# A change to a kernel

A Trainium2 kernel in raw Bass. Each change is traced through the code before it is run; then its result is given, and at the end why.

## The inputs

From the reference program:

~~~python
D_MODEL = 2048
BATCH = 1
SEQ = 512
DEPTH = 1
CHUNK = 64
N_PREV_CHUNKS = 8
BAND = N_PREV_CHUNKS + 1
REL_CLIP = 128
A_HEADS = 8
A_HEAD_DIM = 128
A_WIDTH = A_HEADS * A_HEAD_DIM
LRU_WIDTH = 512
LRU_BLOCKS = 8
LRU_BLOCK_DIM = LRU_WIDTH // LRU_BLOCKS
CONV_WIDTH = 4
LRU_C = 8.0
N_MEM = 256
C_HEADS = 4
C_HEAD_DIM = 128
C_WIDTH = C_HEADS * C_HEAD_DIM
MIX_WIDTH = A_WIDTH + LRU_WIDTH + C_WIDTH
IN_WIDTH = 3 * A_WIDTH + 2 * LRU_WIDTH + C_WIDTH
N_BRANCHES = 3
PEER_HEADS = 8
N_KEYS = 128
N_EXPERTS = N_KEYS * N_KEYS
PEER_QDIM = 256
PEER_HALF = PEER_QDIM // 2
PEER_TOPK = 16
TOK_BLOCK = 128
EPS = 1e-6
NEG = -1e30
kernel_name = "hybrid_chunk_attn_rglru_memxattn_peer"
~~~

The reference program's inputs, by name, type and shape:

~~~text
x: float32 [1, 512, 2048]
mem: float32 [1, 256, 2048]
norm1_g: float32 [2048]
w_in: float32 [2048, 4608]
attn_q_norm_g: float32 [128]
attn_k_norm_g: float32 [128]
rel_bias: float32 [8, 257]
conv_w: float32 [4, 512]
conv_b: float32 [512]
lru_wa: float32 [8, 64, 64]
lru_ba: float32 [512]
lru_wx: float32 [8, 64, 64]
lru_bx: float32 [512]
lru_lambda: float32 [512]
mem_norm_g: float32 [2048]
w_mem_kv: float32 [2048, 1024]
xq_norm_g: float32 [128]
xk_norm_g: float32 [128]
w_gate: float32 [2048, 6144]
b_gate: float32 [6144]
w_branch: float32 [2048, 2048]
w_o: float32 [2048, 2048]
norm2_g: float32 [2048]
w_peer_q: float32 [2048, 2048]
peer_keys: float32 [8, 2, 128, 128]
peer_u: float32 [16384, 2048]
peer_v: float32 [16384, 2048]
~~~

## The kernel

This version passes the check below. Parts that the changes do not touch are left out, as marked.

~~~python
from contextlib import ExitStack
import concourse.bass as bass
import numpy as np
from concourse import mybir
F32 = mybir.dt.float32
U32 = mybir.dt.uint32
F32R = mybir.dt.float32r
ALU = mybir.AluOpType
ACT = mybir.ActivationFunctionType
AX_X = mybir.AxisListType.X
P = 128
D = 2048
KC = D // P
S = 512
# ... lines 15 to 18 left out
HA = 8
HC = 4
DH = 128
LC = 4
# ... lines 23 to 25 left out
EXT = 3 * P
PH = 8
NKEYS = 128
# ... lines 29 to 38 stand in the diff
NEG = -1e30
LOWEST = -3.0e38
SCALE = float(DH) ** -0.5
# ... lines 42 to 54 left out
S_QC = T_QC - T_LRU
S_MIX = T_MIX - T_LRU
S_WO = T_WO - T_LRU
LAG = 4
R_U1 = 3 * PH
R_TAB = R_U1 + JG
R_V = R_TAB + 2 * JG
# ... lines 62 to 70 stand in the diff
NH = HA + HC
ORDER = (0, 2, 1, 3)
FILLS = 4 * (HC + LC)
def fills():
    before, behind, n = [[] for _ in range(NH)], [[] for _ in range(NH)], 2
# ... lines 76 to 85 left out
class Steps:
    def __init__(self, eng, sem):
        self.eng, self.sem, self.start, self.n, self.turn, self.per = eng, sem, 0, 0, None, 0
    def loop(self, turn, per, first=0):
        self.start, self.n, self.turn, self.per = self.start + self.n - first * per, 0, turn, per
    def end(self, turns):
        assert self.n == self.per, (self.n, self.per)
        self.start, self.n, self.turn = self.start + turns * self.per, 0, None
# ... lines 94 to 97 left out
    def wait(self, n=None):
        n = self.start + (self.n if n is None else n)
        self.eng.wait_ge(self.sem, n if self.turn is None else self.turn * self.per + n)
def hybrid_block(nc, x_t, mem_t, g1, g2, gmem, head_g, w_memk, w_memv, w_qk, w_lru_in, w_v, rel_rev,
                 lru_w, lru_vec, w_mix, b_gate, w_o, w_pq, keys, w_exp, u_rows, v_rows, out_t):
    ctx = ExitStack()
    with ctx:
        def sb(name, shape, dt=F32):
            return ctx.enter_context(nc.sbuf_tensor(name, shape, dt))
        def sem(name):
            return ctx.enter_context(nc.semaphore(name))
        ones = sb("ones", [P, P])
        ident = sb("ident", [P, P])
# ... lines 111 to 122 left out
        QM, KV, QC, GL, XL = 0, 4096, 12288, 14336, 16384
        MK, MV, TZ, Z = 18448, 19472, 20496, 22544
        base = -(-nc.sbuf_base // 64) * 64
        def place(name, kib, dims, dt=F32):
            return nc.alloc_sbuf_tensor_at(name, [P, *dims], dt, offset=base + int(kib * 1024))
        xT = place("xT", 0, [KC, S])
# ... lines 129 to 133 left out
        norm_hi = place("norm_hi", 0, [KC, S], F32R)
        norm_lo = place("norm_lo", 32, [KC, S], F32R)
        mix_hi = [place("mix_hi_a", 160, [12, S], F32R), place("mix_hi_b", 190.25, [4, S], F32R)]
        mix_lo = [place("mix_lo_a", 96, [HA, S], F32R), place("mix_lo_b", 152, [LC, S], F32R),
                  place("mix_lo_c", 144, [HC, S], F32R)]
        w_hi = [place(f"w_hi{i}", 80 + 16 * i, [16, P], F32R) for i in range(2)]
# ... lines 140 to 153 stand in the diff
        rst = [place(f"rst{i}", 199.5 + 0.375 * i, [3, TB]) for i in range(2)]
        g_idx = place("g_idx", 200.5, [PAIRS], U32)
        g_w = place("g_w", 201, [PAIRS])
# ... lines 157 to 162 stand in the diff
            v = arena[:, offset:offset + n]
            if len(dims) == 1:
                return v
            names = "abcd"[:len(dims)]
            return v.rearrange(f"p ({' '.join(names)}) -> p {' '.join(names)}", **dict(zip(names[1:], dims[1:])))
# ... lines 168 to 212 left out
        fv = at(MK + 704, TT, TOPK)
        ires = at(MK + 768, TT, TOPK)
        jres = at(MK + 832, TT, TOPK)
        cand = at(Z, TT, TOPK, TOPK)
        pick = at(Z + 1024, 2, TT * TOPK, TOPK)
        route = at(TZ, 3, TT, PH, TOPK)
# ... lines 219 to 225 stand in the diff
        cross_ps = [bank[0][:, 0:MEM], bank[1][:, 0:MEM], bank[2][:, 0:MEM], bank[2][:, MEM:]]
        fill_ps = [bank[3][:, :], bank[7][:, :]]
        rel_dram = nc.dram_tensor("rel_ext", [P, HA, EXT], F32)
        table_dram = nc.dram_tensor("tables", [NTB, P, NKEYS * TB], F32).ap()
        gel_dram = nc.dram_tensor("gelus", [NKEYS, P, ND], F32).ap()
# ... lines 231 to 280 left out
        g_shift, g_exp, route_ok, route_tr, route_copied = (
            sem("g_shift"), sem("g_exp"), sem("route_ok"), sem("route_tr"), sem("route_copied"))
# ... lines 283 to 288 stand in the diff
        tab_mm, tab_copied = sem("tab_mm"), sem("tab_copied")
        tab_out = [sem(f"tab_out{i}") for i in range(2)]
        gel_out = [sem(f"gel_out{i}") for i in range(2)]
        wg_in, act_raw = [sem(f"wg_in{i}") for i in range(2)], [sem(f"act_raw{i}") for i in range(2)]
        u_gelu, act_part, act_ok, y_added = sem("u_gelu"), sem("act_part"), sem("act_ok"), sem("y_added")
# ... lines 294 to 306 left out
        def _(sync):
# ... lines 308 to 312 left out
            def row(w, n):
# ... lines 314 to 317 left out
            for q in range(4):
                sync.dma_start(xT[:, 4 * q:4 * q + 4, :], x_t[:, 4 * q:4 * q + 4, :]).then_inc(x_in[q], 16)
# ... lines 320 to 343 left out
            for q in range(4):
                sync.dma_start(xT[:, 4 * q:4 * q + 4, :], x_t[:, 4 * q:4 * q + 4, :]).then_inc(x_back, 16)
# ... lines 346 to 365 left out
            def store_gelu(e, b):
                sync.wait_ge(u_gelu, e + 1)
                sync.dma_start(gel_dram[bass.ds(e, 1)].rearrange("a p n -> p (a n)"), gel[b][:, :]).then_inc(gel_out[b], 16)
# ... lines 369 to 395 left out
            def store_table(block, b):
                sync.wait_ge(tab_copied, 8 * block + 8)
# ... lines 398 to 405 left out
            for block in range(NTB):
                table_block(block // 2, block % 2, block == 0)
            def load_weights(g, a):
                sync.dma_start(wg[a], table_dram[:, :, bass.ds(JG * TB * g, JG * TB)].rearrange("t p n -> p t n")
                               ).then_inc(wg_in[a], 16)
# ... lines 411 to 417 stand in the diff
            load_expert(n + 3, 1)
            for b in range(2):
                sync.wait_ge(tab_out[b], 16 * (NTB // 2))
            load_weights(0, 0)
            load_gelus(0, 0)
            for n in range(R_TAB + NTB + 1, R_V):
                store_gelu(n - E_R - 1, (n + 1) % 2)
                load_expert(n + 3, (n + 1) % 2)
            with sync.Fori(0, NG - LAG) as g:
                for q in range(2 * JG):
# ... lines 428 to 432 left out
                    if q == 2:
                        sync.wait_ge(act_ok, JG * g + JG)
# ... lines 435 to 441 left out
            for k in range(LAG):
                for q in range(JG):
# ... lines 444 to 449 left out
                    if k < LAG - 1 and q == 0:
                        sync.wait_ge(act_ok, JG * (NG - LAG + k + 1))
                        sync.wait_ge(tile_done, T_PQ + n)
                        load_weights(NG - LAG + k + 1, (k + 1) % 2)
                    if k < LAG - 1 and q == 1:
                        load_gelus(NG - LAG + k + 1, (k + 1) % 2)
            for b in range(4):
# ... lines 457 to 463 stand in the diff
        def _(pool):
            nc.gpsimd.memset(ident[:, :], 0.0).then_inc(pool_step, 1)
# ... lines 466 to 468 left out
            pool.affine_select(out=ident[:, :], in_=ident[:, :], compare_op=ALU.not_equal, fill=1.0, base=0,
# ... lines 470 to 472 left out
            def low_part(slot, number):
                for q in range(4):
                    part = slice(4 * q, 4 * q + 4)
                    pool.wait_ge(quarter_hi, 4 * number + q + 1)
                    nc.gpsimd.tensor_tensor(p_lo[:, part, :], ring[slot][:, part, :], p_hi[:, part, :].bitcast(F32),
                                            ALU.subtract).then_inc(quarter_lo, 1)
# ... lines 479 to 494 left out
            def fill_low(i):
                number, q = S_QC + 1 + i // 4, i % 4
                part = slice(4 * q, 4 * q + 4)
                pool.wait_ge(quarter_hi, 4 * number + q + 1)
                nc.gpsimd.tensor_tensor(p_lo[:, part, :], ring[number % 2][:, part, :], p_hi[:, part, :].bitcast(F32),
                                        ALU.subtract).then_inc(quarter_lo, 1)
# ... lines 501 to 537 left out
            def add_square(c):
# ... lines 539 to 541 left out
                nc.gpsimd.tensor_tensor(sqx, xk, xk, ALU.mult).then_inc(x2_sq, 1)
                pool.wait_ge(x2_sq, c + 1)
                nc.gpsimd.tensor_tensor(sumsq, sumsq, sqx, ALU.add).then_inc(x2_sum, 1)
# ... lines 545 to 550 left out
            def low(n, b):
                pool.wait_ge(split_hi, n + 1)
                nc.gpsimd.tensor_tensor(w_lo[b][:, :, :], ring[b][:, :, :], w_hi[b][:, :, :].bitcast(F32),
                                        ALU.subtract).then_inc(split_lo, 1)
            pool.wait_ge(split_lo, 3)
            low(3, 1)
            with pool.Fori(2, R_DVE // 2) as t:
# ... lines 558 to 583 stand in the diff
                return nc.scalar.activation(out, in_, func, **kw)
            for dst, src in ((vecs[:, 0:KC], g1), (vecs[:, KC:2 * KC], g2), (vecs[:, 2 * KC:], gmem),
                             (hgain[:, :], head_g), (bgate[:, :], b_gate), (lvec[:, :, :], lru_vec)):
                act_e.dma_start(dst, src).then_inc(vec_in, 16)
# ... lines 588 to 599 left out
            for q in range(4):
                act_e.wait_ge(x_in[q], 16)
                f(xsq[:, 4 * q:4 * q + 4, :], xT[:, 4 * q:4 * q + 4, :], ACT.Square).then_inc(x_sq, 1)
            def head_root(n, width, number):
                act_e.wait_ge(head_ss, number)
# ... lines 605 to 626 left out
            def high_part(slot, number, tiles, used, quarters=range(4)):
                act_e.wait_ge(pair_in[slot], 16 * tiles)
                for q in quarters:
                    if q < 3:
                        act_e.wait_ge(part_used, 3 * number + q - 2)
                    else:
                        act_e.wait_ge(tile_done, used)
                    part = slice(4 * q, 4 * q + 4)
                    f(p_hi[:, part, :], ring[slot][:, part, :]).then_inc(quarter_hi, 1)
# ... lines 636 to 694 left out
            def exps(h):
                e = h % 2
                for i in range(TT):
                    if h < HA:
                        q = ORDER[i]
                        act_e.wait_ge(at_a.shifted, TT * h + i + 1)
                        f(band_s(e, q), band_s(e, q), ACT.Exp, bias=nmax[:, e, q:q + 1],
                          accum_out=ssum[:, e, q:q + 1]).then_inc(at_a.exped, 1)
                    else:
                        act_e.wait_ge(at_c.shifted, TT * (h - HA) + (i + 1 if i < 2 else TT))
                        f(cross_s(e, i), cross_ps[i], ACT.Exp, bias=nmax[:, e, i:i + 1], scale=SCALE,
                          accum_out=ssum[:, e, i:i + 1]).then_inc(at_c.exped, 1)
# ... lines 707 to 719 left out
            def fill_high(i):
                number, k = S_QC + 1 + i // 4, i // 4
# ... lines 722 to 783 left out
            for c in range(KC):
                act_e.wait_ge(h2_made, c + 1)
                f(h_hi[:, c, :], h2[c % 2]).then_inc(h2_hi, 1)
# ... lines 787 to 790 left out
            def gelu(e, n, b, first=False):
# ... lines 792 to 794 left out
                f(gel[b][:, :], bank[BANK_U[b]][:, 0:ND], ACT.Gelu_apprx_tanh).then_inc(u_gelu, 1)
# ... lines 796 to 804 left out
            def third_high(q):
                part = slice(4 * q, 4 * q + 4)
                f(w_hi[0][:, part, :], ring[0][:, part, :]).then_inc(third_hi if q < 3 else split_hi, 1)
# ... lines 808 to 833 left out
            for j in range(JG):
# ... lines 835 to 837 left out
                if j == TOK_AFTER:
                    act_e.wait_ge(tok_mm, 1)
                    for b in range(4):
                        f(h_tok[:, 4 * b:4 * b + 4, :], bank[4 + b][:, :].rearrange("p (a n) -> p a n", a=4)).then_inc(tok_copied, 1)
                if j == EXP_AFTER:
                    act_e.wait_ge(g_shift, 1)
                    gv = route[:, 2, :, :, :].rearrange("p m h k -> p (m h k)")
                    f(gv, gv, ACT.Exp).then_inc(g_exp, 1)
# ... lines 846 to 852 stand in the diff
                    gelu(n - E_R - 1, n - 1, (b + 1) % 2)
                    high_ahead(n - 1, (b + 1) % 2)
                    act_e.wait_ge(tab_out[b], 16 * t)
                elif b:
                    gelu(n - E_R - 1, n - 1, 0)
                    high_ahead(n - 1, 0)
                for q in range(8):
                    act_e.wait_ge(tab_mm, 16 * t + 8 * b + q + 1)
                    f(wt[b][:, :, 4 * q:4 * q + 4].rearrange("p j t -> p t j"),
                      bank[4 + q % 4][:, :].rearrange("p (t j) -> p t j", t=4)).then_inc(tab_copied, 1)
            for b in range(2):
                table_block(0, b, True)
            with act_e.Fori(1, NTB // 2) as t:
                for b in range(2):
                    table_block(t, b, False)
# ... lines 868 to 873 stand in the diff
                    if q < JG:
                        act_e.wait_ge(tile_done, n + T_PQ + 1)
                    else:
                        e = JG * g + JG * LAG + q - JG
                        act_e.wait_ge(tile_done, n + T_PQ + 1)
# ... lines 879 to 887 stand in the diff
            with act_e.Fori(G_TURN + 1, NG - LAG) as g:
                expert_pair(g)
# ... lines 890 to 893 left out
        def _(dve):
# ... lines 895 to 901 left out
            for q in range(1, 4):
# ... lines 903 to 905 left out
                v.tensor_tensor(msq[:, 0:4, :], msq[:, 0:4, :], msq[:, 4 * q:4 * q + 4, :], ALU.add).then_inc(mem_acc, 1)
# ... lines 907 to 910 left out
            for c in range(KC):
                v.scalar_tensor_tensor(out=memT[:, c, :], in0=memT[:, c, :], scalar=vecs[:, 2 * KC + c:2 * KC + c + 1],
                                       in1=rt[0][:, 0:MEM], op0=ALU.mult, op1=ALU.mult).then_inc(mem_h, 1)
# ... lines 914 to 916 left out
            v.scalar_tensor_tensor(out=sp[:, 0, :], in0=lam, scalar=-1.0, in1=lam, op0=ALU.mult, op1=ALU.max).then_inc(lam_abs, 1)
            def head_norm(n, dst, width, gain, number):
                dve.wait_ge(head_rt, number)
# ... lines 920 to 924 left out
            for q in range(1, 4):
# ... lines 926 to 928 left out
                v.tensor_tensor(xsq[:, 0:4, :], xsq[:, 0:4, :], xsq[:, 4 * q:4 * q + 4, :], ALU.add).then_inc(x_acc, 1)
# ... lines 930 to 934 left out
            for c in range(KC + 1):
                if c < KC:
                    v.scalar_tensor_tensor(out=hT[:, c, :], in0=xT[:, c, :], scalar=vecs[:, c:c + 1],
                                           in1=rtx, op0=ALU.mult, op1=ALU.mult).then_inc(h_made, 1)
                if c:
                    dve.wait_ge(h_high, c)
                    v.tensor_tensor(norm_lo[:, c - 1, :], hT[:, c - 1, :], norm_hi[:, c - 1, :].bitcast(F32),
                                    ALU.subtract).then_inc(h_ready, 1)
# ... lines 943 to 955 left out
            v.tensor_tensor(sp[:, 5, :], s4, z, ALU.add).then_inc(sp_ok, 1)
# ... lines 957 to 999 left out
            def take(h):
# ... lines 1001 to 1008 left out
                for i, q in enumerate(ORDER):
# ... lines 1010 to 1012 left out
                    row = band_s(e, q)
# ... lines 1014 to 1108 left out
            for c in range(KC + 1):
                if c < KC:
                    if c >= 2:
                        dve.wait_ge(h2_ready, c - 1)
                    v.scalar_tensor_tensor(out=h2[c % 2], in0=xT[:, c, :], scalar=vecs[:, KC + c:KC + c + 1],
                                           in1=rt2, op0=ALU.mult, op1=ALU.mult).then_inc(h2_made, 1)
# ... lines 1115 to 1119 left out
            for q in range(4):
                part = slice(4 * q, 4 * q + 4)
# ... lines 1122 to 1127 left out
            v.tensor_copy(ident_r[:, :], ident[:, :]).then_inc(ident_ok, 1)
# ... lines 1129 to 1145 left out
            with dve.Fori(0, PH // 2) as t:
                st.loop(t, 2 * (15 * TT + 10))
                for e in range(2):
# ... lines 1149 to 1169 left out
                    for side in range(2):
                        dst = route[:, side, :, bass.ds(2 * t + e, 1), :].rearrange("p m a k -> p m (a k)")
# ... lines 1172 to 1175 left out
            step(v.reduce_max(gmx, gv, AX_X))
            v.tensor_tensor(gv, gv, gmx.unsqueeze(2).to_broadcast([P, TT * PH, TOPK]), ALU.subtract).then_inc(g_shift, 1)
            dve.wait_ge(g_exp, 1)
            step(v.reduce_sum(gsum, gv, AX_X))
            step(v.reciprocal(grec, gsum))
            v.tensor_tensor(gv, gv, grec.unsqueeze(2).to_broadcast([P, TT * PH, TOPK]), ALU.mult).then_inc(route_ok, 1)
# ... lines 1182 to 1187 stand in the diff
                dve.wait_ge(split_hi, number)
                v.tensor_tensor(w_lo[b][:, :, :], ring[b][:, :, :], w_hi[b][:, :, :].bitcast(F32), ALU.subtract
                                ).then_inc(split_lo, 1)
            dve.wait_ge(split_lo, R_DVE)
            def one_hots(t, b, first):
                v.tensor_copy(rst[b][:, :, :], routeT[:, :, bass.ds(2 * TB * t + TB * b, TB)]).then_inc(oh_i, 1)
                for q in range(4):
# ... lines 1195 to 1202 left out
                    for i in range(HT):
                        c = HT * q + i
                        v.tensor_scalar(ohB[q][:, i, :], iota[:, :], rst[b][:, 1, c:c + 1], rst[b][:, 2, c:c + 1],
                                        ALU.is_equal, ALU.mult).then_inc(oh_b, 1)
                    if q == 1:
                        low((b + 1) % 2, 2 * t + b + R_TAB + 2)
            for b in range(2):
                one_hots(0, b, True)
            with dve.Fori(1, NTB // 2) as t:
# ... lines 1212 to 1218 stand in the diff
            def weigh(g, a, j):
                raw = act_in[a][:, j, :]
                v.tensor_tensor(raw.rearrange("p (a b) -> p a b", a=NTB), raw.rearrange("p (a b) -> p a b", a=NTB),
                                wg[a][:, :, TB * j:TB * j + TB], ALU.mult).then_inc(act_part, 1)
                dve.wait_ge(act_part, 2 * JG * g + 2 * j + 1)
                v.tensor_copy(act_hi[a][:, j, :], raw).then_inc(act_part, 1)
                dve.wait_ge(act_part, 2 * JG * g + 2 * j + 2)
                v.tensor_tensor(act_lo[a][:, j, :], raw, act_hi[a][:, j, :].bitcast(F32), ALU.subtract).then_inc(act_ok, 1)
            dve.wait_ge(wg_in[0], 16)
            dve.wait_ge(act_raw[0], 16)
            dve.sem_inc(gath_free, 2)
            for j in range(JG):
                weigh(0, 0, j)
# ... lines 1232 to 1248 stand in the diff
                    v.tensor_tensor(xT[:, c, 0:ND], xT[:, c, 0:ND], bank[4 + c % 4][:, 0:ND], ALU.add).then_inc(y_added, 1)
            def experts(g, gathered):
                for q in range(2 * JG):
                    n = 2 * JG * g + q + R_V
                    if q < JG:
                        add_outputs(n, q)
                    low(q % 2, n + 3)
                    if q == 11:
                        dve.wait_ge(wg_in[0], 16 * g + 32)
                        dve.wait_ge(act_raw[0], 16 * g + 32)
                    if 11 <= q < 15:
                        weigh(g + 1, 0, 2 * (q - 11))
                        weigh(g + 1, 0, 2 * (q - 11) + 1)
                    gathered(g, q)
            def dots(g, q):
# ... lines 1264 to 1287 stand in the diff
            for k in range(LAG):
                a = (k + 1) % 2
                for q in range(JG):
# ... lines 1291 to 1294 left out
                    if k < LAG - 1 and q == 3:
                        dve.wait_ge(wg_in[a], 16 * (NG - LAG + 1 + (k + 1) // 2) if a == 0 else 16 * (k // 2 + 1))
                        dve.wait_ge(act_raw[a], 16 * (NG - LAG + 1 + (k + 1) // 2) if a == 0 else 16 * (k // 2 + 1))
# ... lines 1298 to 1309 stand in the diff
            def mm(out, lhsT, rhs, start=True, stop=True):
                return nc.tensor.matmul(out, lhsT, rhs, start=start, stop=stop)
            def project(n, out, rhs):
                landed(pe, n)
                for k in range(KC):
                    ins = mm(out, ring[n % SLOTS][:, k, :], rhs(k), start=(k == 0), stop=(k == KC - 1))
                ins.then_inc(tile_done, 1)
            def head_sum(n, width, number):
                pe.wait_ge(head_sq, number)
                mm(bank[4 + n % 2][:, 0:width], ones[:, :], sq[n % 2][:, 0:width]).then_inc(head_ss, 1)
# ... lines 1320 to 1358 left out
            def project_split(number, out, r_hi, r_lo, between=None):
                for q in range(4):
                    pe.wait_ge(quarter_lo, 4 * number + q + 1)
# ... lines 1362 to 1368 left out
            def lru_gates(p):
                side = p // 2
                pe.wait_ge(lw_in, 64)
                for k in (2 * (p % 2), 2 * (p % 2) + 1):
# ... lines 1373 to 1375 left out
                    mm(bank[6 + k % 2][:, :], lw[:, side, k, :], xc[:, k, :]).then_inc(lru_mm, 1)
# ... lines 1377 to 1428 left out
            def turn(h):
# ... lines 1430 to 1497 left out
            with pe.Fori(0, KC) as c:
# ... lines 1499 to 1503 left out
                first = (0, HA, HA + LC, KC)
# ... lines 1505 to 1551 left out
            def u_tile(e, n, b, out, first=False, between=None):
                pe.wait_ge(split_lo, n + 1)
                if not first:
                    pe.wait_ge(u_gelu, e - 1)
                for part in range(4):
                    ins = u_quarter(b, out, part)
                    if part == 1 and between is not None:
                        between()
                ins.then_inc(tile_done, 1)
# ... lines 1561 to 1578 left out
            for part in range(4):
                if part < 3:
                    pe.wait_ge(third_lo, part + 1)
# ... lines 1582 to 1592 left out
            for j in range(JG):
                n = R_U1 + j
                u_tile(n - E_R, n, n % 2, bank[BANK_U[n % 2]][:, 0:ND])
                if j == TOK_AFTER:
                    pe.wait_ge(ident_ok, 1)
# ... lines 1598 to 1605 stand in the diff
                    pe.wait_ge(tok_copied, 4)
                    for w in range(3):
                        for m in range(TG):
                            ins = nc.tensor.transpose(bank[4 + w][:, m * P:(m + 1) * P],
                                                      route[:, w, m, :, :].rearrange("p h k -> p (h k)"), ident[:, :])
                        ins.then_inc(route_tr, 1)
            pe.wait_ge(route_copied, 3)
            def tables(t, b, first):
                n = 2 * t + b + R_TAB
                for q in range(4):
                    k = 8 * t + 4 * b + q
                    pe.wait_ge(oh_a, k + 1)
                    pe.wait_ge(oh_b, HT * k + HT)
                    for half in range(2):
                        if not (first and b == 0 and q < 2):
                            pe.wait_ge(tab_copied, 2 * k + half - 3)
# ... lines 1622 to 1626 left out
                    if q == 0:
                        pe.wait_ge(split_lo, n + 1)
                        pe.wait_ge(u_gelu, n - E_R - 1)
                    ins = u_quarter(b, bank[BANK_U[b]][:, 0:ND], q)
                ins.then_inc(tile_done, 1)
            for b in range(2):
                tables(0, b, True)
# ... lines 1634 to 1642 stand in the diff
                    if c % 2 == 0:
                        pe.wait_ge(split_lo, n0 + c // 2 + 1)
                    pe.wait_ge(y_added, KC * g + c + KC - 3)
                    for j in range(JG):
                        if c == 0:
# ... lines 1648 to 1654 stand in the diff
                v_products(g, 0, 2 * JG * g + R_V)
                for j in range(JG):
                    pe.wait_ge(split_lo, 2 * JG * g + R_V + JG + j + 1)
                    pe.wait_ge(u_gelu, JG * g + JG * LAG + j - 3)
                    for part in range(4):
                        ins = u_quarter(j % 2, bank[j % 4][:, 0:ND], part)
# ... lines 1661 to 1667 stand in the diff
                    ins.then_inc(tail_tr, 1)
def stationary(w):
    k, n = w.shape
# ... lines 1671 to 1714 left out
~~~

## The check

Each version is built for the chip and then run in the instruction-level simulator with its race detector on. The run must end, and the outputs must be finite and agree with the reference within bounds. A version can fail by a data race, a semaphore race, a deadlock, NaN or inf, wrong values, a read of memory that it has not written, or a refusal by the build. The simulator fills memory that was never written with NaN and refuses most reads of bytes that still belong to an earlier tile. The race detector takes semaphore waits and drains, with what follows from them, as order. Queue order serves between TensorE's matmuls and transposes, except in the row-tile case below; on another engine it does not order a compute instruction's write after an earlier compute instruction's read, whatever the distance. It also counts as data races, when nothing orders them, two engines on one PSUM bank and 32-partition quadrant, reads included; two matmuls from different row tiles of one tiling mode into one bank and quadrant; and two Pool instructions in which different Q7 cores both read or both write the same 16 partitions, the cores being counted from each operand's start partition. A wait on an engine's compute instruction covers its earlier compute instructions. Most reads of SBUF or PSUM bytes last written under another tensor's name are refused, padding included.

## Change 1, to the kernel above

~~~diff
--- before.py
+++ after.py
@@ -29,10 +29,13 @@
 TOPK = 16
 JG = 8
 NG = NKEYS // JG
-ND = S - P
+NX = 16
+NS = P // NX
+TM = S - P
+ND = TM - NX
 TG = TT - 1
 TB = 32
-NTB = ND // TB
+NTB = TM // TB
 HT = TB // 4
 PAIRS = PH * TOPK
 EPS = 1e-6
@@ -62,9 +65,12 @@
 R_DVE = R_TAB + 1
 TOK_AFTER, EXP_AFTER, ROUTE_AFTER = 4, 5, 6
 BANK_U = (2, 3)
-G_TURN = 6
-N_DOT = (PAIRS - JG) // G_TURN
-N_ADD = 2 * JG + 2
+ROWS_U = PAIRS + TOPK
+N_FIRST = 4
+N_DOT = 2 * JG + 4
+G_TURN = (ROWS_U - N_FIRST) // N_DOT
+N_TURN = 2 * JG + 2
+N_ADD = 2 * JG + 6
 R_TAIL = R_V + 2 * JG * (NG - LAG)
 R_END = R_TAIL + JG * LAG
 E_R = 2 * PH
@@ -140,14 +146,16 @@
         w_lo = [place(f"w_lo{i}", 88 + 16 * i, [16, P], F32R) for i in range(2)]
         h_hi = place("h_hi", 32, [KC, S], F32R)
         h_lo = place("h_lo", 112, [KC, S], F32R)
-        h_tok = place("h_tok", 32, [KC, S])[:, :, ND:]
-        g_acc = place("g_acc", 112, [KC, S])[:, :, ND:]
-        ohA = [place("ohA", 112, [KC, S])[:, HT * i:HT * i + HT, ND:] for i in range(2)]
+        h_tok = place("h_tok", 32, [KC, S])[:, :, TM:]
+        x_tok = place("x_tok", 112, [KC, S])[:, :, TM:]
+        g_acc = place("g_acc", 32, [KC, S])[:, :, TM:]
+        x_acc2 = place("x_acc2", 112, [KC, S])[:, :, TM:]
+        ohA = [place("ohA", 112, [KC, S])[:, HT * i:HT * i + HT, TM:] for i in range(2)]
         ohB = [place(f"ohB{i}", 180.5 + 4 * i, [HT, P]) for i in range(4)]
         wt = [place(f"wt{i}", (144, 164.5)[i], [NKEYS, TB]) for i in range(2)]
-        act_hi = [place("act_hi", 144, [JG, ND], F32R)[:, :, :], place("act_hi2", 32, [KC, S], F32R)[:, 0:JG, 0:ND]]
-        act_lo = [place("act_lo", 156, [JG, ND], F32R)[:, :, :], place("act_lo2", 32, [KC, S], F32R)[:, JG:, 0:ND]]
-        act_in = [place("act_in", 156, [JG, ND])[:, :, :], place("act_in2", 32, [KC, S])[:, JG:, 0:ND]]
+        act_hi = [place("act_hi", 144, [JG, TM], F32R)[:, :, :], place("act_hi2", 32, [KC, S], F32R)[:, 0:JG, 0:TM]]
+        act_lo = [place("act_lo", 156, [JG, TM], F32R)[:, :, :], place("act_lo2", 32, [KC, S], F32R)[:, JG:, 0:TM]]
+        act_in = [place("act_in", 156, [JG, TM])[:, :, :], place("act_in2", 32, [KC, S])[:, JG:, 0:TM]]
         wg = [place("wg", 168, [NTB, JG * TB])[:, :, :], place("wg2", 112, [KC, S])[:, 0:NTB, 0:JG * TB]]
         grow = [place(f"grow{i}", 180 + 8 * i, [D]) for i in range(2)]
         gel = [place(f"gel{i}", 196.5 + 1.5 * i, [ND]) for i in range(2)]
@@ -157,6 +165,13 @@
         g_dot = place("g_dot", 201.5, [PAIRS])
         g_act = place("g_act", 202, [PAIRS])
         g_col = [place(f"g_col{i}", 202.5 + i / 16, [1], U32) for i in range(4)]
+        x_of = place("x_of", 201.5, [PAIRS], U32)
+        x_wof = place("x_wof", 202, [PAIRS])
+        x_idx = place("x_idx", 200.25, [TOPK], U32)
+        x_w = place("x_w", 200.3125, [TOPK])
+        x_dot = place("x_dot", 200.375, [TOPK])
+        x_act = place("x_act", 200.4375, [TOPK])
+        x_sel = place("x_sel", 202.75, [NX])
         ident_r = place("ident_r", 203, [P], F32R)
         def at(offset, *dims):
             n = int(np.prod(dims))
@@ -219,7 +234,7 @@
         gmx = at(MV, TT * PH)
         gsum = at(MV + 32, TT * PH)
         grec = at(MV + 64, TT * PH)
-        routeT = at(XL, 3, ND)
+        routeT = at(XL, 3, TM)
         bank = [ctx.enter_context(nc.psum_tensor(f"bank{i}", [P, S], F32)) for i in range(8)]
         t_ps = [bank[4][:, :], bank[5][:, 0:3 * P], bank[6][:, 0:2 * P], bank[5][:, 3 * P:]]
         band_ps = [bank[0][:, 3 * P:], bank[2][:, 0:2 * P], bank[0][:, 0:3 * P], bank[1][:, :]]
@@ -283,6 +298,8 @@
         ident_ok, tok_mm, tok_copied = sem("ident_ok"), sem("tok_mm"), sem("tok_copied")
         acc_zero, gath_col, gath_free, gath_gelu, gath_act = (
             sem("acc_zero"), sem("gath_col"), sem("gath_free"), sem("gath_gelu"), sem("gath_act"))
+        x_ready, x_put, x_made, x_mm, x_copied, x_spread = (
+            sem("x_ready"), sem("x_put"), sem("x_made"), sem("x_mm"), sem("x_copied"), sem("x_spread"))
         gath_in = [sem(f"gath_in{i}") for i in range(2)]
         tail_tr, tail_added = sem("tail_tr"), sem("tail_added")
         oh_i, oh_a, oh_b = sem("oh_i"), sem("oh_a"), sem("oh_b")
@@ -411,7 +428,8 @@
             def load_gelus(g, a):
                 for b in range(2):
                     sync.wait_ge(gel_out[b], 64 * g + 64)
-                sync.dma_start(act_in[a], gel_dram[bass.ds(JG * g, JG)].rearrange("j p n -> p j n")).then_inc(act_raw[a], 16)
+                sync.dma_start(act_in[a][:, :, 0:ND], gel_dram[bass.ds(JG * g, JG)].rearrange("j p n -> p j n")
+                               ).then_inc(act_raw[a], 16)
             n = R_TAB + NTB
             store_gelu(n - E_R - 1, 1)
             store_table(NTB - 1, 1)
@@ -457,7 +475,7 @@
                 sync.wait_ge(y_added, KC * NG + 4 * b + 4)
                 sync.dma_start(out_t[:, 4 * b:4 * b + 4, 0:ND], xT[:, 4 * b:4 * b + 4, 0:ND]).then_inc(out_done, 16)
             for b in range(4):
-                sync.wait_ge(tail_added, b + 1)
+                sync.wait_ge(tail_added, b + 2)
                 sync.dma_start(out_t[:, 4 * b:4 * b + 4, ND:], xT[:, 4 * b:4 * b + 4, ND:]).then_inc(out_done, 16)
             sync.wait_ge(out_done, 16 * 8)
         @block.gpsimd
@@ -558,26 +576,41 @@
                 for b in range(2):
                     low(2 * t + b, b)
             low(R_DVE - 1, (R_DVE - 1) % 2)
-            def column(number, i, b):
-                nc.gpsimd.tensor_copy(g_col[b][:, :], g_idx[:, bass.ds(i, 1)]).then_inc(gath_col, 1)
-            def gather(number, rows, t, last):
+            pool.wait_ge(x_ready, 2)
+            for k in range(NS):
+                part, of = slice(NX * k, NX * k + NX), slice(TOPK * k, TOPK * k + TOPK)
+                pool.dma_start(x_idx[part, :], x_of[P - NX:, of]).then_inc(x_put, 16)
+                pool.dma_start(x_w[part, :], x_wof[P - NX:, of]).then_inc(x_put, 16)
+            def column(index, i, b):
+                nc.gpsimd.tensor_copy(g_col[b][:, :], index[:, bass.ds(i, 1)]).then_inc(gath_col, 1)
+            def gather(first, rows, index, t, following=None):
                 for b in range(4):
-                    pool.wait_ge(gath_free, 4 * t + b + 1 + number * PAIRS)
-                    pool.wait_ge(gath_col, 4 * t + b + 1 + number * PAIRS)
+                    pool.wait_ge(gath_free, 4 * t + b + 1 + first)
+                    pool.wait_ge(gath_col, 4 * t + b + 1 + first)
                     pool.sem_inc(pool_held, 1)
                     pool.indirect_dma_start(grow[b % 2][:, :], None, rows, bass.IndirectOffsetOnAxis(g_col[b][:, :], 0)
                                             ).then_inc(gath_in[b % 2], 16)
-                    if not last or b < 2:
-                        column(number, 4 * t + b + 2, (b + 2) % 4)
-                    elif number == 0:
-                        column(1, b - 2, b - 2)
+                    if following is None or b < 2:
+                        column(index, 4 * t + b + 2, (b + 2) % 4)
+                    else:
+                        column(following, b - 2, b - 2)
+            def gather_all(first, rows, index, count, following):
+                with pool.Fori(0, count // 4 - 1) as t:
+                    gather(first, rows, index, t)
+                gather(first, rows, index, count // 4 - 1, following)
+            pool.wait_ge(x_copied, 4)
+            for k in range(NS):
+                pool.dma_start(x_tok[NX * k:NX * k + NX, :, :], grow[1][0:NX, :].rearrange("p (a n) -> p a n", a=KC)
+                               ).then_inc(x_spread, 16)
+            pool.wait_ge(x_put, 32 * NS)
+            pool.wait_ge(x_spread, 16 * NS)
             pool.wait_ge(gath_free, 1)
             for b in range(2):
-                column(0, b, b)
-            for number, rows in enumerate((u_rows, v_rows)):
-                with pool.Fori(0, PAIRS // 4 - 1) as t:
-                    gather(number, rows, t, False)
-                gather(number, rows, PAIRS // 4 - 1, True)
+                column(g_idx, b, b)
+            gather_all(0, u_rows, g_idx, PAIRS, x_idx)
+            gather_all(PAIRS, u_rows, x_idx, TOPK, g_idx)
+            gather_all(ROWS_U, v_rows, g_idx, PAIRS, x_idx)
+            gather_all(ROWS_U + PAIRS, v_rows, x_idx, TOPK, x_idx)
         @block.scalar
         def _(act_e):
             def f(out, in_, func=ACT.Copy, **kw):
@@ -846,7 +879,7 @@
                 if j == ROUTE_AFTER:
                     for k in range(3):
                         act_e.wait_ge(route_tr, k + 1)
-                        f(routeT[:, k, :], bank[4 + k][:, 0:ND]).then_inc(route_copied, 1)
+                        f(routeT[:, k, :], bank[4 + k][:, 0:TM]).then_inc(route_copied, 1)
             def table_block(t, b, first):
                 n = 2 * t + b + R_TAB
                 if not first:
@@ -868,6 +901,10 @@
             for n in range(R_TAB + NTB - 1, R_V):
                 gelu(n - E_R, n, n % 2)
                 high_ahead(n, n % 2)
+                if n == R_TAB + NTB:
+                    act_e.wait_ge(x_mm, 1)
+                    for b in range(4):
+                        f(grow[1][0:NX, S * b:S * b + S], bank[4 + b][0:NX, :]).then_inc(x_copied, 1)
             def expert_pair(g, turn=False):
                 for q in range(2 * JG):
                     n = 2 * JG * g + q + R_V
@@ -879,9 +916,10 @@
                         act_e.wait_ge(gel_out[q % 2], 8 * e - 8 * (q % 2))
                         f(gel[q % 2][:, :], bank[q % 4][:, 0:ND], ACT.Gelu_apprx_tanh).then_inc(u_gelu, 1)
                     high_ahead(n, q % 2)
-                    if turn and q == JG:
-                        act_e.wait_ge(gath_free, 2 + PAIRS)
+                    if turn and q == 0:
+                        act_e.wait_ge(gath_free, 2 + ROWS_U)
                         f(g_act[:, :], g_dot[:, :], ACT.Gelu_apprx_tanh).then_inc(gath_gelu, 1)
+                        f(x_act[:, :], x_dot[:, :], ACT.Gelu_apprx_tanh).then_inc(gath_gelu, 1)
             with act_e.Fori(0, G_TURN) as g:
                 expert_pair(g)
             expert_pair(G_TURN, True)
@@ -1182,6 +1220,11 @@
             gi, gj, gw = (route[:, w, TG, :, :].rearrange("p h k -> p (h k)") for w in range(3))
             step(v.scalar_tensor_tensor(out=g_idx[:, :], in0=gi, scalar=float(NKEYS), in1=gj, op0=ALU.mult, op1=ALU.add))
             step(v.tensor_copy(g_w[:, :], gw))
+            xi, xj, xw = (route[:, w, TG - 1, :, :].rearrange("p h k -> p (h k)") for w in range(3))
+            v.scalar_tensor_tensor(out=x_of[:, :], in0=xi, scalar=float(NKEYS), in1=xj, op0=ALU.mult, op1=ALU.add
+                                   ).then_inc(x_ready, 1)
+            v.tensor_copy(x_wof[:, :], xw).then_inc(x_ready, 1)
+            v.reduce_sum(x_sel[:, :], ident[:, :].rearrange("p (s t) -> p t s", s=NS), AX_X).then_inc(x_made, 1)
             dve.wait_ge(tok_mm, 1)
             dve.wait_ge(route_copied, 3)
             def low(b, number):
@@ -1212,7 +1255,6 @@
                 for b in range(2):
                     one_hots(t, b, False)
             dve.wait_ge(tab_mm, 8 * NTB)
-            v.memset(g_acc, 0.0).then_inc(acc_zero, 1)
             dve.sem_inc(y_added, KC)
             for n in range(R_TAB + NTB + 1, R_V):
                 low(n % 2, n + 1)
@@ -1232,17 +1274,31 @@
                 if j % 4 == 3:
                     low(j // 4, R_V + j // 4 + 1)
             dve.wait_ge(tok_copied, 4)
+            dve.wait_ge(x_put, 32 * NS)
+            def a_row(n, b):
+                dve.wait_ge(gath_in[b], 8 * n + 16 - 8 * b)
+                return grow[b][:, :].rearrange("p (a n) -> p a n", a=KC)
             def dot(i, b):
-                dve.wait_ge(gath_in[b], 8 * i + 16 - 8 * b)
-                row = grow[b][:, :].rearrange("p (a n) -> p a n", a=KC)
+                row = a_row(i, b)
                 v.scalar_tensor_tensor(out=row, in0=row, scalar=1.0, in1=h_tok, op0=ALU.mult, op1=ALU.mult,
                                        accum_out=g_dot[:, bass.ds(i, 1)]).then_inc(gath_free, 1)
+            def x_row_dot(i, b):
+                row = a_row(i + PAIRS, b)
+                v.scalar_tensor_tensor(out=row, in0=row, scalar=1.0, in1=x_tok, op0=ALU.mult, op1=ALU.mult,
+                                       accum_out=x_dot[:, i:i + 1]).then_inc(gath_free, 1)
             def gather_add(i, b):
-                dve.wait_ge(gath_in[b], 8 * i + (16 - 8 * b) + 8 * PAIRS)
-                dve.wait_ge(gath_free, i + PAIRS + 2)
-                row = grow[b][:, :].rearrange("p (a n) -> p a n", a=KC)
+                row = a_row(i + ROWS_U, b)
+                dve.wait_ge(gath_free, i + ROWS_U + 2)
                 v.scalar_tensor_tensor(out=g_acc, in0=row, scalar=g_act[:, bass.ds(i, 1)], in1=g_acc,
                                        op0=ALU.mult, op1=ALU.add).then_inc(gath_free, 1)
+            def x_row_add(i, b):
+                row = a_row(i + ROWS_U + PAIRS, b)
+                dve.wait_ge(gath_free, i + ROWS_U + PAIRS + 2)
+                v.scalar_tensor_tensor(out=x_acc2, in0=row, scalar=x_act[:, i:i + 1], in1=x_acc2,
+                                       op0=ALU.mult, op1=ALU.add).then_inc(gath_free, 1)
+            for i in range(N_FIRST):
+                dot(i, i % 2)
+            dve.wait_ge(x_spread, 16 * NS)
             def add_outputs(n, q):
                 dve.wait_ge(tile_done, n + T_PQ + 1)
                 for c in (2 * q, 2 * q + 1):
@@ -1264,24 +1320,40 @@
                 extra = (0, 3, 6, 9)
                 i = q + sum(x < q for x in extra)
                 for more in range(1 + (q in extra)):
-                    dot(N_DOT * g + i + more, (i + more) % 2)
+                    dot(N_DOT * g + N_FIRST + i + more, (i + more) % 2)
+            def last_dots(g, q):
+                extra = (0, 3, 6, 9)
+                i = N_DOT * g + N_FIRST + q + sum(x < q for x in extra)
+                for k in range(i, i + 1 + (q in extra)):
+                    if k < PAIRS:
+                        dot(k, k % 2)
+                    else:
+                        x_row_dot(k - PAIRS, k % 2)
+                    if k == PAIRS - 1:
+                        dve.wait_ge(gath_free, 2 + PAIRS)
+                        v.memset(g_acc, 0.0).then_inc(acc_zero, 1)
             def turn(g, q):
-                if q < JG:
-                    dot(N_DOT * G_TURN + q, q % 2)
-                if q == JG:
-                    dve.wait_ge(gath_gelu, 1)
+                if q == 0:
+                    dve.wait_ge(gath_gelu, 2)
                     v.tensor_tensor(g_act[:, :], g_act[:, :], g_w[:, :], ALU.mult).then_inc(gath_act, 1)
-                    dve.wait_ge(gath_act, 1)
-                    dve.wait_ge(acc_zero, 1)
-                if q >= JG:
-                    gather_add(q - JG, q % 2)
+                    v.tensor_tensor(x_act[:, :], x_act[:, :], x_w[:, :], ALU.mult).then_inc(gath_act, 1)
+                    dve.wait_ge(gath_free, 2 + ROWS_U)
+                    v.memset(x_acc2, 0.0).then_inc(acc_zero, 1)
+                    dve.wait_ge(gath_act, 2)
+                    dve.wait_ge(acc_zero, 2)
+                    return
+                extra = (3, 8, 13)
+                i = q - 1 + sum(x < q for x in extra)
+                for k in range(i, i + 1 + (q in extra)):
+                    gather_add(k, k % 2)
             def added(g, q):
-                extra = (2, 6)
+                extra = (0, 2, 5, 8, 11, 14)
                 i = q + sum(x < q for x in extra)
                 for more in range(1 + (q in extra)):
-                    gather_add(N_ADD * (g - G_TURN - 1) + JG + i + more, (i + more) % 2)
-            with dve.Fori(0, G_TURN) as g:
+                    gather_add(N_ADD * (g - G_TURN - 1) + N_TURN + i + more, (i + more) % 2)
+            with dve.Fori(0, G_TURN - 1) as g:
                 experts(g, dots)
+            experts(G_TURN - 1, last_dots)
             experts(G_TURN, turn)
             with dve.Fori(G_TURN + 1, NG - LAG) as g:
                 experts(g, added)
@@ -1298,12 +1370,19 @@
                     if k < LAG - 1 and 3 <= q < 7:
                         weigh(NG - LAG + k + 1, a, 2 * (q - 3))
                         weigh(NG - LAG + k + 1, a, 2 * (q - 3) + 1)
-                    i = JG + N_ADD * (NG - LAG - G_TURN - 1) + JG * k + q
-                    if i < PAIRS:
-                        gather_add(i, i % 2)
+                    extra = (2, 5) if k < LAG - 1 else (3,)
+                    i = N_TURN + N_ADD * (NG - LAG - G_TURN - 1) + (JG + 2) * k + q + sum(x < q for x in extra)
+                    for m in range(i, i + 1 + (q in extra)):
+                        if m < PAIRS:
+                            gather_add(m, m % 2)
+                        elif m < ROWS_U:
+                            x_row_add(m - PAIRS, m % 2)
+            dve.wait_ge(tail_tr, 1)
+            v.tensor_tensor(xT[:, :, ND:TM], xT[:, :, ND:TM], bank[4][:, 0:KC * NX].rearrange("p (a n) -> p a n", a=KC),
+                            ALU.add).then_inc(tail_added, 1)
             for b in range(4):
-                dve.wait_ge(tail_tr, b + 1)
-                v.tensor_tensor(xT[:, 4 * b:4 * b + 4, ND:], xT[:, 4 * b:4 * b + 4, ND:],
+                dve.wait_ge(tail_tr, b + 2)
+                v.tensor_tensor(xT[:, 4 * b:4 * b + 4, TM:], xT[:, 4 * b:4 * b + 4, TM:],
                                 bank[b][:, :].rearrange("p (a n) -> p a n", a=4), ALU.add).then_inc(tail_added, 1)
         @block.tensor
         def _(pe):
@@ -1598,8 +1677,8 @@
                     pe.wait_ge(sc_copied, 2 * PH)
                     for c in range(KC):
                         dst = bank[4 + c // 4][:, (c % 4) * P:(c % 4 + 1) * P]
-                        mm(dst, h_hi[:, c, ND:], ident_r[:, :], start=True, stop=False)
-                        ins = mm(dst, h_lo[:, c, ND:], ident_r[:, :], start=False, stop=True)
+                        mm(dst, h_hi[:, c, TM:], ident_r[:, :], start=True, stop=False)
+                        ins = mm(dst, h_lo[:, c, TM:], ident_r[:, :], start=False, stop=True)
                     ins.then_inc(tok_mm, 1)
                 if j == ROUTE_AFTER:
                     pe.wait_ge(route_ok, 1)
@@ -1634,9 +1713,16 @@
             with pe.Fori(1, NTB // 2) as t:
                 for b in range(2):
                     tables(t, b, False)
+            def x_tokens():
+                pe.wait_ge(tab_copied, 8 * NTB)
+                for c in range(KC):
+                    dst = bank[4 + c // 4][0:NX, (c % 4) * P:(c % 4 + 1) * P]
+                    mm(dst, h_hi[:, c, ND:TM], ident_r[:, :], start=True, stop=False)
+                    ins = mm(dst, h_lo[:, c, ND:TM], ident_r[:, :], start=False, stop=True)
+                ins.then_inc(x_mm, 1)
             for n in range(R_TAB + NTB, R_V):
-                u_tile(n - E_R, n, n % 2, bank[BANK_U[n % 2]][:, 0:ND])
-            pe.wait_ge(tab_copied, 8 * NTB)
+                u_tile(n - E_R, n, n % 2, bank[BANK_U[n % 2]][:, 0:ND], False, x_tokens if n == R_TAB + NTB else None)
+            pe.wait_ge(x_copied, 4)
             def v_products(g, a, n0):
                 for c in range(KC):
                     b = (c // 2) % 2
@@ -1648,7 +1734,7 @@
                             pe.wait_ge(act_ok, JG * g + j + 1)
                         part = JG * (c % 2) + j
                         ins = split_mm(bank[4 + c % 4][:, 0:ND], w_hi[b][:, part, :], w_lo[b][:, part, :],
-                                       act_hi[a][:, j, :], act_lo[a][:, j, :], j == 0, j == JG - 1)
+                                       act_hi[a][:, j, 0:ND], act_lo[a][:, j, 0:ND], j == 0, j == JG - 1)
                     if c % 2:
                         ins.then_inc(tile_done, 1)
             with nc.Fori(0, NG - LAG, engines=[pe.engine], head_slot={pe.engine: 0}) as g:
@@ -1661,7 +1747,12 @@
                     ins.then_inc(tile_done, 1)
             for k in range(LAG):
                 v_products(NG - LAG + k, k % 2, R_TAIL + JG * k)
-            pe.wait_ge(gath_free, 2 + 2 * PAIRS)
+            pe.wait_ge(gath_free, 2 + 2 * ROWS_U)
+            pe.wait_ge(x_made, 1)
+            pe.wait_ge(y_added, KC * NG + 13)
+            for c in range(KC):
+                ins = mm(bank[4][:, NX * c:NX * c + NX], x_acc2[:, c, :], x_sel[:, :])
+            ins.then_inc(tail_tr, 1)
             for c in range(KC):
                 ins = nc.tensor.transpose(bank[c // 4][:, (c % 4) * P:(c % 4 + 1) * P], g_acc[:, c, :], ident[:, :])
                 if c % 4 == 3:
~~~

### Trace

1. Hunks in order.
 - Constants: NX=16, NS=8, TM=384, ND=368, NTB=TM//32=12, ROWS_U=144, N_FIRST=4, N_DOT=20, G_TURN=140//20=7, N_TURN=18, N_ADD=22.
 - Buffers: `x_tok`, `x_acc2` at 112 KiB and `g_acc` at 32 KiB, all on columns TM:. `act_hi/lo/in` stay TM wide. Small `x_*` tiles sit at 200.25 to 202.8125. `routeT` is TM wide.
 - Semaphores: six new `x_*`.
 - Sync: `load_gelus` fills only `act_in[a][:, :, 0:ND]`. The output tail waits `b + 2`.
 - Pool: x_idx/x_w DMAs, spread of x_tok, four gather passes.
 - ACT: routeT width, copy of banks 4-7 into `grow[1]`, two gelus at q=0.
 - DVE: x_of, x_wof, x_sel, new dot/add schedule, moved memsets, extra tail add.
 - PE: `x_tokens`, V products at ND width, selection matmuls into bank 4.

2. Small-tile layout. rst1 ends at 199.875+0.375=200.25. x_idx, x_w, x_dot, x_act take 64 B each, ending at 200.5, where g_idx begins. g_col ends at 202.75, x_sel at 202.8125, ident_r starts at 203. Among the small tiles shown, no new overlap except x_of/g_dot and x_wof/g_act. Their DMA readers raise x_put 16 times by 16 = 256, and `dve.wait_ge(x_put, 32 * NS)` waits 256 before the first dot. ACT writes g_act only after gath_free reaches 146, which follows that wait.

3. Does the token mapping hold? Group TG-1=2 covers tokens 256..383, and partitions 112..127 are tokens 368..383, the columns ND:TM. Partition 16k+s receives token s and picks 16k..16k+15. x_sel[p,t] sums ident[p,16s+t], which is 1 where p%16=t. The selection matmul therefore sums the eight partial rows of each token. Consistent.

4. x_tokens. It waits tab_copied 96, so banks 4-7 and the ohB reads under grow[1] are finished. Output is 16 partitions in each bank, and ACT copies after x_mm. PE waits `x_copied, 4` before v_products reuses the banks. Pool spreads grow[1] and waits x_spread 128 before gathering, so no gather overwrites the staging early. The stationary slices h_hi/h_lo[:, c, ND:TM] lie outside wg2's columns 0:256; act_hi2/lo2 are written by weigh with a=1, later than act_ok/wg loads. The exact order of that first a=1 load is partly in omitted lines.

5. Dot counts. First four: 0..3. Turns 0..5: 20g+4 up to 123. Turn 6: 124..143, with k=127 the last h_tok dot, followed by a wait for 130 and the memset of g_acc. gath_free then stands at 2+144=146, which is what ACT waits for. gath_in for i=0 is 16, for i=1 is 8+16-8=16, for i=143 is 1144+8=1152=72*16. All match.

6. Add counts. Turn 7 gives q=1..15 plus 3 extras = 18. Turns 8..11 give 88, total 106. The tail starts at 106, 116, 126, 136; the last covers 136..143, and m=144 is dropped by `elif m < ROWS_U`. Final gath_free is 2+288=290=`2 + 2 * ROWS_U`. Pool's four passes total 288 gathers. No missing increment.

7. Could the turn deadlock? DVE at q=0 waits gath_gelu 2. ACT there needs gath_free 146, already delivered in turn 6. Pool needs gath_free i+1 for gather i, with 2 given ahead. Progress is possible on the printed lines.

8. Bank 4 tail. The last bank-4 output add is c=12 of the last group: 16 initial + 15*16 + 13 = 269 = `KC * NG + 13`. PE waits exactly that. The DVE tail add waits tail_tr 1, the others b+2, and sync waits tail_added b+2. These agree.

9. Who writes act_in columns 368:384? `load_gelus` now writes `act_in[a][:, :, 0:ND]`, that is columns 0..367. Its consumer `weigh` is printed whole and not touched: `raw = act_in[a][:, j, :]` is 384 columns, viewed with a=NTB=12 and 32 each, and multiplied by `wg[a][:, :, TB * j:TB * j + TB]`. So weigh(0, 0, 0) reads columns 368..383, the last 64 bytes of a 1536-byte row.

10. Does another printed line fill them under the name act_in? The gelus are ND wide in `gel` and in `gel_dram`; ACT does not write act_in; the diff adds memsets only for g_acc and x_acc2. The only other act_in writer is weigh's own in-place product, which reads first. Before the change, the DMA covered all 384 columns, so no filler was needed.

11. What is in those bytes? For a=0, j=0 they lie at 156 KiB+1472 B, inside wt0 (144 to 160 KiB), last written by ACT's table copy under the name wt0. Reading them as act_in is a read of another tensor's data. For a=1, the same columns of act_in2 lie in h_hi rows 8.., again another name. Later passes would find act_lo's bytes.

12. Is it harmless because the V products read only 0:ND? The numbers are unused by `act_hi[a][:, j, 0:ND]`, so the output would not change, but the read by tensor_tensor is real and the check refuses it. Is it instead a race? Sync waits tab_out for both slots before load_weights(0, 0) and load_gelus, and DVE waits wg_in and act_raw, so the old wt0 accesses are ordered before the read.

13. Weighing. The schedule, counts and layout close. The remaining fault is certain on every schedule: the first `weigh(0, 0, 0)`, ahead of every dot and gather use, should be refused for reading sixteen columns per row that act_in never received. The forecast is a stale or unwritten read.

Verdict before the run: it reads memory that it has not written, or goes out of bounds (chance of passing: 8 in 100).

### Result

The version read memory that it had not written, or went out of bounds.

~~~text
RuntimeError: Attempt to read data for sbuf tensor act_in_87 (id: 58) accessed memory that's potentially conflicting with
  - wt0_81 (line 133, 
~~~

## Trying a fix

Steps 9 and 11 found it: `act_in_87` is slot 0's tile and `wt0_81` the old table in its columns 368 to 383; the message is cut after "line 133". `weigh` must stop at ND, since slot 1 and later `act_lo` bytes repeat the slip.

~~~diff
--- before.py
+++ after.py
@@ -1260,11 +1260,14 @@
                 low(n % 2, n + 1)
             def weigh(g, a, j):
-                raw = act_in[a][:, j, :]
-                v.tensor_tensor(raw.rearrange("p (a b) -> p a b", a=NTB), raw.rearrange("p (a b) -> p a b", a=NTB),
-                                wg[a][:, :, TB * j:TB * j + TB], ALU.mult).then_inc(act_part, 1)
+                raw = act_in[a][:, j, 0:ND]
+                full = TB * (NTB - 1)
+                rest = act_in[a][:, j, full:ND]
+                v.tensor_tensor(rest, rest, wg[a][:, NTB - 1, TB * j:TB * j + ND - full], ALU.mult)
+                whole = act_in[a][:, j, 0:full].rearrange("p (a b) -> p a b", a=NTB - 1)
+                v.tensor_tensor(whole, whole, wg[a][:, 0:NTB - 1, TB * j:TB * j + TB], ALU.mult).then_inc(act_part, 1)
                 dve.wait_ge(act_part, 2 * JG * g + 2 * j + 1)
-                v.tensor_copy(act_hi[a][:, j, :], raw).then_inc(act_part, 1)
+                v.tensor_copy(act_hi[a][:, j, 0:ND], raw).then_inc(act_part, 1)
                 dve.wait_ge(act_part, 2 * JG * g + 2 * j + 2)
-                v.tensor_tensor(act_lo[a][:, j, :], raw, act_hi[a][:, j, :].bitcast(F32), ALU.subtract).then_inc(act_ok, 1)
+                v.tensor_tensor(act_lo[a][:, j, 0:ND], raw, act_hi[a][:, j, 0:ND].bitcast(F32), ALU.subtract).then_inc(act_ok, 1)
             dve.wait_ge(wg_in[0], 16)
             dve.wait_ge(act_raw[0], 16)
~~~

Eleven blocks of 32 plus 16 columns make 368, exactly what `load_gelus` fills and `v_products` reads. The 16-column product comes first without an increment, so `act_part` stays at two per `j`, and the wait on the later product covers it. The remaining risk is a second fault hidden so far, in the new gather schedule or tail, or in a left-out line; the printed counts close, so passing is likely. Chance of passing: 77 in 100.

The patched version passed the check.

The run confirms that with `weigh` stopped at ND the check passes; a chip run was not made. It is a cure: the read is gone, and no wait or count of `act_part` changed. Each `weigh` gains one DVE multiply, ordered by the wait on the one behind it. The tiles stay TM wide with sixteen unused columns, and each slot's narrowing was not tested alone. In slot 0 only rows 0 and 1 have columns 368 to 383 under `wt0`, which ends at 160 KiB; those of the rows after them lie past it.

## Why change 1 failed

The check's stated rule decides the case: most reads of bytes last written under another tensor's name are refused, `weigh`'s here among them, whether or not a later result uses them. Before the change ND was itself 384, so the DMA filled the whole row that `weigh` read. A chip would likely not be harmed (not run): the operations are elementwise, and the V products read only columns `0:ND`.

The trace in hindsight. The forecast was right, and by the real cause. Step 9 decided it by setting the narrowed DMA beside the untouched full-width `raw`; steps 10 and 11 found no other writer and placed the bytes. Recounted: 146 and 290 for `gath_free`, 1152 for the last first-phase `gath_in`, 269 for `y_added`, 18 + 88 = 106 adds before the tail, 96 for `tab_copied`. All hold. One detail of step 2 is loose: the last `g_col` tile is 4 bytes at 202.6875 KiB, so its data ends just after that and not at 202.75, which leaves the finding of no other new overlap among the small tiles shown as it was. Step 4 left the first a = 1 load partly to omitted lines. The patched version passed with only `weigh` altered, so the order of that load, the layout, the selection sums, bank 4 and the turn's waits are borne out in the simulator, not on a chip.

To carry over. When a change narrows the DMA or other write that fills a tile but keeps the tile's allocated width, check every reader that may reach past the new width, as one that slices with `:` or regroups the full row does, even one outside the diff and even if later code ignores the extra columns.
